# A change to a kernel

A Trainium2 kernel in Tile. Each change is traced through the code before it is run; then its result is given, and at the end why.

## The inputs

From the reference program:

~~~python
D_MODEL = 1024
BATCH = 1
SEQ = 256
DEPTH = 2
GRID_W = 64
CTX_LEN = 256
ROPE_BASE = 10000.0
CONV_K = 5
CHUNK = 64
Q_BLOCK = 128
EPS = 1e-6
N_BRANCH = 4
BRANCH_W = D_MODEL // 2
DIFF_H = 4
DIFF_HD = 64
DIFF_QK = DIFF_H * 2 * DIFF_HD
DIFF_V = DIFF_H * 2 * DIFF_HD
ML_H = 4
ML_DK = 64
ML_DV = 128
ML_QK = 2 * ML_H * ML_DK
ML_V = ML_H * ML_DV
ML_GATES = 4 * ML_H
MLA_H = 4
MLA_Q_RANK = 384
MLA_KV_RANK = 256
MLA_NOPE = 64
MLA_ROPE = 32
MLA_V = 128
SSD_H = 8
SSD_P = 64
SSD_G = 2
SSD_N = 64
D_INNER = SSD_H * SSD_P
SSD_XBC = D_INNER + 2 * SSD_G * SSD_N
SSD_DT = 2 * SSD_H
D_FF = 4 * D_MODEL
DN_ALPHA = (2 * DEPTH) ** 0.25
DN_BETA = (8 * DEPTH) ** -0.25
IN_SPLITS = (DIFF_QK, DIFF_QK, DIFF_V,
             ML_QK, ML_V, ML_V, ML_GATES,
             MLA_Q_RANK, MLA_KV_RANK, MLA_ROPE,
             D_INNER, SSD_XBC, SSD_DT)
IN_COLS = sum(IN_SPLITS)
kernel_name = 'hybrid_gated_diffusion_block'
~~~

The reference program's inputs, by name, type and shape:

~~~text
x: float32 [1, 256, 1024]
c: float32 [1, 1024]
ctx: float32 [1, 256, 1024]
c_ctx: float32 [1024]
w_mod: float32 [2, 1024, 6144]
b_mod: float32 [2, 6144]
w_in: float32 [2, 1024, 5056]
diff_lambda: float32 [2, 4, 64]
diff_subln: float32 [2, 128]
ml_conv_w: float32 [2, 5, 512]
ml_conv_b: float32 [2, 512]
ml_gate_b: float32 [2, 4, 4]
ml_norm: float32 [2, 512]
mla_q_norm: float32 [2, 384]
mla_kv_norm: float32 [2, 256]
mla_w_uq: float32 [2, 384, 384]
mla_w_ukv: float32 [2, 256, 768]
ssd_conv_w: float32 [2, 5, 768]
ssd_conv_b: float32 [2, 768]
ssd_dt_bias: float32 [2, 2, 8]
ssd_a_log: float32 [2, 2, 8]
ssd_d: float32 [2, 8]
ssd_norm: float32 [2, 512]
w_gate: float32 [2, 4, 1024, 1024]
b_gate: float32 [2, 4, 1024]
w_branch: float32 [2, 4, 512, 1024]
w_o: float32 [2, 1024, 1024]
ln1_g: float32 [2, 1024]
ln1_b: float32 [2, 1024]
w_up: float32 [2, 1024, 4096]
b_up: float32 [2, 4096]
w_down: float32 [2, 4096, 1024]
b_down: float32 [2, 1024]
ln2_g: float32 [2, 1024]
ln2_b: float32 [2, 1024]
~~~

## The kernel

This version passes the check below. Parts that the changes do not touch are left out, as marked.

~~~python
import math
from contextlib import ExitStack
import numpy as np
import concourse.bass as bass
import concourse.tile as tile
from concourse import mybir
from concourse._compat import with_exitstack
F32 = mybir.dt.float32
F32R = mybir.dt.float32r
AF = mybir.ActivationFunctionType
ALU = mybir.AluOpType
AX = mybir.AxisListType
PSUM = bass.MemoryType.PSUM
DRAM = bass.MemoryType.DRAM
P = 128
D = 1024
KT = D // P
T = 512
NT = T // P
CTX = 256
L = 2
EPS = 1e-6
ALPHA = (2 * L) ** 0.25
PRIO = 2500
C_BMOD, C_BGATE, C_BUP, C_BDOWN, C_CW, C_CB, C_SUB, C_MLN, C_QN, C_KVN, C_SSN, C_SSD = (
    0, 48, 80, 112, 120, 170, 180, 181, 185, 188, 190, 194)
NC_COLS = 198
R_GB, R_AL = 0, 32
NR = 56
FM_MLQ, FM_MLK, FM_X, FM_B, FM_C, FM_O, FM_Z, FM_Q, FM_K = 0, 2, 4, 8, 9, 10, 14, 18, 22
K_ID, K_MF, K_MB, K_DC, K_DS, K_QC, K_QS, K_E2, K_LS, K_LM, K_GM, K_SG = (
    0, 128, 256, 384, 640, 896, 1152, 1408, 1472, 1600, 1728, 1740)
NK = 1764
class Kern:
    def __init__(self, ctx, tc, ap, dbg=None):
        self.tc, self.nc, self.ap, self.dbg = tc, tc.nc, ap, dbg
        nc = tc.nc
        pool = lambda name, bufs, **kw: ctx.enter_context(tc.tile_pool(name=name, bufs=bufs, **kw))
        self.cst = pool("cst", 1)
        self.raw = pool("raw", 3)
        self.wsp = pool("wsp", 3)
# ... lines 42 to 45 left out
        self.vp = pool("vp", 4)
        self.lp = pool("lp", 17)
# ... lines 48 to 50 left out
        self.mm_ps = pool("mm_ps", 2, space=PSUM)
# ... lines 52 to 54 left out
        self.dram = pool("dramp", 1, space=DRAM)
    def dump(self, name, ap):
        if self.dbg is not None:
            self.dbg(self.nc, name, ap)
    def big(self, dt=F32):
        return self.lp.tile([P, 512], dt, tag="L", name="L")
    def tmp(self, shape=(P, 512), dt=F32):
        return self.tp.tile(list(shape), dt, tag="T", name="T")
    def dt_(self):
        return self.dtp.tile([P, 512], F32, tag="D", name="D")
    def ops(self):
        return self.o_ps.tile([P, 512], F32, tag="O", name="O")
    def small(self, n, dt=F32, p=P):
        return self.sp.tile([p, n], dt, tag="s%d" % n, name="s%d" % n)
    def mm(self):
        return self.mm_ps.tile([P, 512], F32, tag="mm", name="mm")
    def mx(self):
        return self.mx_ps.tile([P, 512], F32, tag="mx", name="mx")
    def br(self, dt=F32R):
        return self.brp.tile([P, 4, 512], dt, tag="br", name="br")
    def soon(self):
        return self.tc.high_priority(offset=PRIO)
    def load(self, src, n):
        nc = self.nc
        self.bg_n += 1
        if self.bg and self.bg_n % self.bg_every == 0:
            self.bg.pop(0)()
        raw = self.raw.tile([P, 1024], F32, tag="raw", name="raw")
        hi = self.wsp.tile([P, 1024], F32R, tag="whi", name="whi")
        lo = self.wsp.tile([P, 1024], F32R, tag="wlo", name="wlo")
        nc.sync.dma_start(raw[:, :n], src)
        with self.soon():
            nc.scalar.activation(hi[:, :n], raw[:, :n], AF.Copy)
            nc.vector.tensor_sub(lo[:, :n], raw[:, :n], hi[:, :n].bitcast(F32))
        return hi, lo
    def split(self, src, hi, lo):
        self.nc.scalar.activation(hi, src, AF.Copy)
        self.nc.vector.tensor_sub(lo, src, hi.bitcast(F32))
    def three(self, ps, a, b, first, last):
        mm = self.nc.tensor.matmul
        mm(ps, a[0], b[0], start=first, stop=False)
        mm(ps, a[0], b[1], start=False, stop=False)
        mm(ps, a[1], b[0], start=False, stop=last)
    def fm(self, w, off, rhs, ps, first=True, last=True, m=P):
        n = len(rhs)
        for k in range(n):
            s = slice(off + k * m, off + (k + 1) * m)
            self.three(ps, (w[0][:, s], w[1][:, s]), rhs[k], first and k == 0, last and k == n - 1)
    def tm(self, src, n, kper, lhs, toks, use):
        ps = {t: self.mx() for t in toks}
# ... lines 105 to 116 left out
    def tm2(self, src, kper, lhs, toks, use):
        nk = len(lhs)
        for half in range(2):
# ... lines 120 to 130 left out
            for t in toks:
                use(t, half, ps[t - t % 2][:, (t % 2) * 256:(t % 2) * 256 + 256])
    def tr(self, out, in_):
        self.nc.tensor.transpose(out, in_, self.ident[: in_.shape[0], : in_.shape[0]])
    def rsqrt(self, out, in_, eps, scale=1.0):
        nc = self.nc
        n = in_.shape[-1]
        t = self.small(n)
        nc.vector.tensor_scalar(t, in_, scale, eps, op0=ALU.mult, op1=ALU.add)
        nc.gpsimd.tensor_tensor(out, t, self.mhalf[:, 0:1].to_broadcast([P, n]), op=ALU.pow)
    def ln_stats(self, x):
        nc = self.nc
        st = self.sp.tile([P, 2, 6], F32, tag="bst", name="bst")
        for i in range(2):
            nc.vector.bn_stats(st[:, i, :], x[:, i * 512:(i + 1) * 512])
        mv = self.small(2)
        nc.vector.bn_aggr(mv, st)
        rs = self.small(1)
        self.rsqrt(rs, mv[:, 1:2], EPS)
        return mv, rs
    def ln_mod(self, x, toks, col_sc, col_sh, l, hdst, stats=None):
        nc = self.nc
        xn = {}
        for t in toks:
            xt = x(t)
            mv, rs = stats[t] if stats else self.ln_stats(xt)
            nm = self.small(1)
            nc.vector.scalar_tensor_tensor(nm, mv[:, 0:1], -1.0, rs, op0=ALU.mult, op1=ALU.mult)
            xn[t] = [self.tmp(), self.tmp()]
            nc.vector.tensor_scalar(xn[t][0], xt[:, 0:512], mv[:, 0:1], rs[:, 0:1], op0=ALU.subtract, op1=ALU.mult)
            nc.scalar.activation(xn[t][1], xt[:, 512:1024], AF.Identity, bias=nm, scale=rs)
        s = toks[0] // 2
        c = slice(s * CTX, (s + 1) * CTX)
        for k in range(KT):
            ps = self.mx()
            for t in toks:
                self.tr(ps[:, t * P:(t + 1) * P], xn[t][k // 4][:, (k % 4) * P:(k % 4 + 1) * P])
            h32 = self.tmp()
            nc.scalar.activation(h32[:, c], ps[:, c], AF.Identity, bias=self.mod(l, col_sh + k, s), scale=self.mod(l, col_sc + k, s))
            self.split(h32[:, c], hdst[k][0][:, c], hdst[k][1][:, c])
    def mod(self, l, c, s):
        return self.modt[l][:, c, s:s + 1]
    def setup(self):
        nc, ap = self.nc, self.ap
        cc = self.cst.tile([P, KT, 2], F32, name="cc")
        nc.sync.dma_start(cc, ap["cond"])
        k = self.cst.tile([P, NK], F32, name="kc")
# ... lines 178 to 181 left out
        self.mhalf = self.cst.tile([P, 1], F32, name="mhalf")
        nc.gpsimd.memset(self.mhalf, -0.5)
        self.cols = self.cst.tile([P, L, NC_COLS], F32, name="cols")
        nc.gpsimd.dma_start(self.cols, ap["cols"])
        self.rows = self.cst.tile([P, L, NR], F32, name="rows")
        nc.gpsimd.dma_start(self.rows, ap["rows"].partition_broadcast(P))
        self.e2 = self.cst.tile([P, 64], F32R, name="e2")
        nc.vector.tensor_copy(self.e2, k[:, K_E2:K_E2 + 64])
        th = self.cst.tile([P, KT, 2], F32, name="cth")
        nc.scalar.activation(th, cc, AF.Tanh, scale=0.5)
        nc.vector.scalar_tensor_tensor(th, th, 1.0, cc, op0=ALU.add, op1=ALU.mult)
        self.ct = self.cst.tile([P, KT, 32], F32, name="ct")
        nc.vector.memset(self.ct, 0.0)
        nc.vector.tensor_scalar(self.ct[:, :, 0:2], th, 0.5, None, op0=ALU.mult)
        self.modt = [self.cst.tile([P, 48, 2], F32, name="modt%d" % l) for l in range(L)]
        self.hb, self.abc, self.nlam, self.subc, self.mlnc, self.dh = [], [], [], [], [], []
        for l in range(L):
# ... lines 199 to 201 left out
            hb = self.cst.tile([P, 32], F32, name="hb%d" % l)
            nc.vector.tensor_scalar(hb, c[:, C_BGATE:C_BGATE + 32], 0.5, None, op0=ALU.mult)
            self.hb.append(hb)
            ab = self.cst.tile([P, 24], F32, name="ab%d" % l)
            nc.scalar.activation(ab, r[:, R_AL:R_AL + 24], AF.Exp)
            self.abc.append(ab)
            lp = self.cst.tile([P, 2, 64], F32, name="lamp%d" % l)
# ... lines 209 to 212 left out
            ls = self.cst.tile([P, 2], F32, name="lams%d" % l)
            nc.vector.reduce_sum(ls, lp, axis=AX.X)
            nc.scalar.activation(ls, ls, AF.Exp)
            nl = self.cst.tile([P, 1], F32, name="nlam%d" % l)
# ... lines 217 to 219 left out
            sc = self.cst.tile([P, 1], F32, name="subc%d" % l)
            nc.vector.tensor_scalar(sc, c[:, C_SUB:C_SUB + 1], 1.0 - lam_init, None, op0=ALU.mult)
            self.subc.append(sc)
            mn = self.cst.tile([P, 4], F32, name="mlnc%d" % l)
            nc.vector.tensor_scalar(mn, c[:, C_MLN:C_MLN + 4], 0.5, None, op0=ALU.mult)
            self.mlnc.append(mn)
            dh = self.cst.tile([P, 4], F32, name="dh%d" % l)
            nc.vector.tensor_scalar(dh, c[:, C_SSD:C_SSD + 4], 0.5, None, op0=ALU.mult)
            self.dh.append(dh)
        self.xdram = self.dram.tile([T, D], F32, name="xdram")
    def mod_steps(self, l, chunks, bank, tile=None):
        nc = self.nc
        st = {}
        def step(k):
            if k == 0:
                st["ps"] = bank()
            raws = []
            for a in range(0, len(chunks), 2):
                if tile is None:
                    raw = self.raw.tile([P, 1024], F32, tag="raw", name="raw")
                    raws += [raw[:, 0:512], raw[:, 512:1024]]
                    nc.sync.dma_start(raw, self.ap["w_mod"][l, k * P:(k + 1) * P, chunks[a] * 512:chunks[a] * 512 + 1024])
                else:
                    for i in range(2):
                        raws.append(tile())
                        nc.sync.dma_start(raws[-1], self.ap["w_mod"][l, k * P:(k + 1) * P, chunks[a + i] * 512:chunks[a + i] * 512 + 512])
            for j in range(len(chunks)):
                nc.tensor.matmul(st["ps"][32 * j:32 * j + 32, :], self.ct[:, k, :], raws[j],
                                 start=k == 0, stop=k == KT - 1, tile_position=(0, 32 * j))
            if k == KT - 1:
                finish()
        def finish():
            n = 32 * len(chunks)
            sb = self.dt_()
            nc.scalar.activation(sb[0:n, :], st["ps"][0:n, :], AF.Copy)
            pt = self.mx()
            for b in range(4):
                self.tr(pt[:, b * P:b * P + n], sb[0:n, b * P:(b + 1) * P])
            for j, ch in enumerate(chunks):
                c0 = 4 * ch
                m = self.modt[l][:, c0:c0 + 4, :]
                nc.vector.tensor_tensor(m, pt.rearrange("p (b r) -> p b r", r=P)[:, :, 32 * j:32 * j + 2],
                                        self.cols[:, l, C_BMOD + c0:C_BMOD + c0 + 4].unsqueeze(2).to_broadcast([P, 4, 2]), op=ALU.add)
                if ch // 2 in (1, 4):
                    nc.vector.tensor_scalar(m, m, 1.0, None, op0=ALU.add)
                elif ch // 2 == 2:
                    nc.vector.tensor_scalar(m, m, 0.5, None, op0=ALU.mult)
        return [lambda k=k: step(k) for k in range(KT)]
    def win_fm(self, l, i, c0=0):
        w = self.load(self.ap["w_in_fm"][l, i], 1024)
        ps = self.mm()
        self.fm(w, 0, [(h[0][:, c0:], h[1][:, c0:]) for h in self.h], ps[:, c0:])
        return ps
    def misc(self, l):
        nc = self.nc
        self.ckv = {}
        g = self.gp.tile([P, NT, 32], F32, name="gts")
        self.gts = g
        self.krt = self.mxkr = None
        kr = self.gp.tile([P, NT, 32], F32, name="krt")
# ... lines 280 to 283 left out
        ss = self.small(4)
        junk = {}
        def use(t, ps):
            nc.vector.tensor_tensor(g[:, t, :], ps[:, 288:320], gb, op=ALU.add)
            nc.scalar.activation(kr[:, t, :], ps[:, 256:288], AF.Copy)
            j = self.dt_()
            nc.scalar.activation(j[:, 0:256], ps[:, 0:256], AF.Square, accum_out=ss[:, t:t + 1])
            nc.scalar.activation(ckv[t // 2][:, t % 2, :], ps[:, 0:256], AF.Copy)
        self.tm(lambda c: self.ap["w_in_ms"][l, c], 320, 2, self.h, range(NT), use)
        rs = self.small(4)
# ... lines 294 to 296 left out
    def tok_major(self, l, name, toks, use):
        self.tm2(lambda half, c: self.ap[name][l, half, c], 4, self.h, toks, use)
    def gates(self, l):
        nc = self.nc
        G = self.gts
        gt = lambda nm: self.gp.tile([P, NT, 24], F32, name=nm)
# ... lines 303 to 318 left out
        AL = self.tmp().rearrange("p (t c) -> p t c", t=NT)
# ... lines 320 to 325 left out
        ps = self.ops()
# ... lines 327 to 329 left out
        AR, IR, CI, SF, M = rt(), rt(), rt(), rt(), rt()
        nc.scalar.activation(AR, ps[0:64, :], AF.Copy)
        nc.scalar.activation(IR, ps[64:128, :], AF.Copy)
        F, B = slice(0, 32), slice(32, 64)
        scan = nc.vector.tensor_tensor_scan
        AS = rt()
# ... lines 336 to 348 left out
        sm = lambda nm: self.gp.tile([64, 4], F32, name=nm)
        ME, TO, MP, DC = sm("gME"), sm("gTO"), sm("gMP"), sm("gDC")
# ... lines 351 to 370 left out
        rhl = self.gp.tile([P, 512], F32R, name="rhl")
# ... lines 372 to 374 left out
        cl = lambda nm: self.gp.tile([P, NT, 64], F32, name=nm)
# ... lines 376 to 391 left out
        Dx = self.gp.tile([64, 12, 4], F32, name="Dx")
        nc.vector.tensor_tensor(Dx, self.kc[0:64, K_GM:K_GM + 12].unsqueeze(2).to_broadcast([64, 12, 4]),
                                DC.unsqueeze(1).to_broadcast([64, 12, 4]), op=ALU.mult)
        ps = self.ops()
        nc.tensor.matmul(ps[:, 0:32], self.kc[0:64, K_LS:K_LS + P], Dx[:, 0:8, :], start=True, stop=True)
        nc.tensor.matmul(ps[:, 32:48], self.kc[0:64, K_LM:K_LM + P], Dx[:, 8:12, :], start=True, stop=True)
        dec = self.gp.tile([P, 48], F32, name="dec")
# ... lines 399 to 401 left out
    ORDER = ((0, 1, 2, 3), (1, 0, 3, 2))
    def conv(self, l, i, ps, c0, silu_out):
        nc = self.nc
        raw = self.dt_()
# ... lines 406 to 419 left out
    def decay_rows(self, row, js):
        nc = self.nc
        ps = self.mx()
        a, b = js[0] * P, (js[-1] + 1) * P
        nc.tensor.matmul(ps[:, a:b], self.e2[:, row:row + 1].to_broadcast([P, P]), self.rhl[:, a:b], start=True, stop=True)
        E = self.tmp()
        for j in js:
            nc.scalar.activation(E[:, j * P:(j + 1) * P], ps[:, j * P:(j + 1) * P], AF.Relu, bias=self.C1[:, j, row:row + 1], scale=-1.0)
        nc.scalar.activation(E[:, a:b], E[:, a:b], AF.Exp, scale=-1.0)
        return E
    def masked(self, S, js, scale, dst):
        n = len(js)
        v = lambda x: x[:, js[0] * P:(js[-1] + 1) * P].rearrange("p (b t) -> p b t", t=P)
        for d in range(2):
            self.nc.vector.scalar_tensor_tensor(v(dst[d]), v(S), scale, self.mask[d].unsqueeze(1).to_broadcast([P, n, P]),
                                                op0=ALU.mult, op1=ALU.mult)
    def mlstm_in(self, l, js, which):
        if which[0] == 0:
            self.qk = []
        for i in which:
            c0 = 0 if (i >= 2 or js[0] == 0) else CTX
            ps = self.win_fm(l, FM_MLQ + i, c0)
            o = self.big()
            self.conv(l, i, ps, c0, o)
            self.qk.append(o)
    def mlstm_v(self, l, js):
        nc = self.nc
        self.mv = {}
        def use(t, half, ps):
            if half == 0:
                self.mv[t] = self.vp.tile([P, 4, 129], F32, tag="v", name="v")
                nc.vector.memset(self.mv[t][:, :, 128:129], 1.0)
            nc.scalar.activation(self.mv[t][:, 2 * half:2 * half + 2, 0:128], ps.rearrange("p (h e) -> p h e", h=2), AF.Copy)
        self.tok_major(l, "w_in_mv", range(NT), use)
    def mlstm(self, l, js):
# ... lines 455 to 467 left out
        for d in range(2):
            prev = None
            for b in self.ORDER[d][:3]:
# ... lines 471 to 479 left out
                st = self.sp.tile([P, 2, 129], F32, tag="st", name="st")
# ... lines 481 to 487 left out
        before = [{self.ORDER[d][i]: state[d][self.ORDER[d][i - 1]] for i in range(1, 4)} for d in range(2)]
        H = {j: self.big() for j in js}
        for h in range(4):
            r0, m = 64 * (h % 2), h // 2
            S = self.mx()
# ... lines 493 to 495 left out
            W = [self.tmp(), self.tmp()]
            self.masked(S, js, 1.0 / 32, W)
            a, b_ = js[0] * P, (js[-1] + 1) * P
            for d in range(2):
                E = self.decay_rows(32 * d + 8 + h, js)
                nc.vector.tensor_tensor(W[d][:, a:b_], E[:, a:b_], W[d][:, a:b_], op=ALU.mult)
            for j in js:
                c = slice(j * P, (j + 1) * P)
                X = self.mx()[:, 0:258].rearrange("p (a e) -> p a e", a=2)
                Y = self.mx()[:, 0:258].rearrange("p (a e) -> p a e", a=2)
# ... lines 506 to 524 left out
    def mlstm_o(self, l, js):
        nc = self.nc
        c0 = js[0] * P
        self.so = so = []
        for i in range(4):
            ps = self.win_fm(l, FM_O + i, c0)
            o = self.big()
            nc.scalar.activation(o[:, c0:], ps[:, c0:], AF.Tanh, scale=0.5)
            nc.vector.tensor_scalar(o[:, c0:], o[:, c0:], 1.0, None, op0=ALU.add)
            so.append(o)
    def mlstm_out(self, l, js):
        nc = self.nc
        so = self.so
        bh, bl = self.br(), self.br()
        v = lambda x: x.rearrange("p (h e) -> p h e", h=4)
        for j0 in js[::2]:
            pair = (j0, j0 + 1)
            rs, hn, pt = {}, {}, {}
            for j in pair:
                ss, rs[j] = self.small(4), self.small(4)
                hn[j] = self.tmp()
                for h in range(4):
                    nc.scalar.activation(hn[j][:, 0:P], self.mH[j][:, h * P:(h + 1) * P], AF.Square, accum_out=ss[:, h:h + 1])
                self.rsqrt(rs[j], ss, EPS, 1.0 / 128)
            for j in pair:
                nc.vector.tensor_tensor(v(hn[j]), v(self.mH[j]), rs[j].unsqueeze(2).to_broadcast([P, 4, P]), op=ALU.mult)
            for j in pair:
                pt[j] = self.mx()
                for h in range(4):
                    self.tr(pt[j][:, h * P:(h + 1) * P], hn[j][:, h * P:(h + 1) * P])
            for j in pair:
                c = slice(j * P, (j + 1) * P)
                for h in range(4):
                    nc.vector.scalar_tensor_tensor(hn[j][:, h * P:(h + 1) * P], pt[j][:, h * P:(h + 1) * P], self.mlnc[l][:, h:h + 1],
                                                   so[h][:, c], op0=ALU.mult, op1=ALU.mult)
                self.split(v(hn[j]), bh[:, :, c], bl[:, :, c])
        return bh, bl
    def ssd_in(self, l, js):
        self.xbc = []
        for i in range(6):
            c0 = 0 if (i < 5 or js[0] == 0) else CTX
            ps = self.win_fm(l, FM_X + i, c0)
            o = self.big()
            self.conv(l, 4 + i, ps, c0, o)
            self.xbc.append(o)
    def ssd(self, l, js):
        nc = self.nc
        xT, BT, CT = self.xbc[0:4], self.xbc[4], self.xbc[5]
        a, b_ = js[0] * P, (js[-1] + 1) * P
        nj = len(js)
        ps = self.mx()
        for t in range(NT):
            self.tr(ps[:, t * P:(t + 1) * P], BT[:, t * P:(t + 1) * P])
        bt = self.big()
        nc.scalar.activation(bt, ps, AF.Copy)
        Sm = []
        for g in range(2):
            S = self.mx()
            for j in js:
                c = slice(j * P, (j + 1) * P)
                nc.tensor.matmul(S[:, c], BT[64 * g:64 * g + 64, c], CT[64 * g:64 * g + 64, c], start=True, stop=True)
            Sm.append([self.big(), self.big()])
            self.masked(S, js, 0.125, Sm[g])
        v = lambda x: x.rearrange("p (b h e) -> p b h e", b=NT, h=2)
        self.sY = []
        for m in range(4):
            g = m // 2
            r = slice(64 * g, 64 * g + 64)
            ps = self.mx()
            for t in range(NT):
                self.tr(ps[:, t * P:(t + 1) * P], xT[m][:, t * P:(t + 1) * P])
            xt = self.tmp()
            nc.scalar.activation(xt, ps, AF.Copy)
            bc = lambda col, i, n: col[:, i, :].unsqueeze(3).to_broadcast([P, n, 2, 64])
            yi = self.tmp()
            seen = set()
            for d in range(2):
                xw = self.tmp()
                nc.vector.tensor_tensor(v(xw), v(xt), self.WS[:, :, 32 * d + 2 * m:32 * d + 2 * m + 2].unsqueeze(3).to_broadcast([P, NT, 2, 64]),
                                        op=ALU.mult)
                od = self.ORDER[d]
                ps = self.mx()
                for i in range(3):
                    b = od[i]
                    nc.tensor.matmul(ps[r, i * P:(i + 1) * P], bt[:, b * P + 64 * g:b * P + 64 * g + 64], xw[:, b * P:(b + 1) * P],
                                     start=True, stop=True, tile_position=(0, 64 * g))
                st = self.sp.tile([P, 3, P], F32, tag="sst", name="sst", bufs=2)
                nc.scalar.activation(st[r], ps[r, 0:384].rearrange("p (a e) -> p a e", a=3), AF.Copy)
                for i in (1, 2):
                    for hh in range(2):
                        e = slice(64 * hh, 64 * hh + 64)
                        dc = self.decs[r, d, 2 * (m % 2) + hh, od[i]:od[i] + 1]
                        nc.vector.scalar_tensor_tensor(st[r, i, e], st[r, i - 1, e], dc, st[r, i, e], op0=ALU.mult, op1=ALU.add)
                ps = self.mx()
                lst = [i for i in range(1, 4) if od[i] in js]
                for i in lst:
                    c = slice(od[i] * P, (od[i] + 1) * P)
                    nc.tensor.matmul(ps[:, c], CT[r, c], st[r, i - 1, :], start=True, stop=True)
                bl = sorted(od[i] for i in lst)
                new = [b for b in bl if b not in seen]
                old = [b for b in bl if b in seen]
                for grp, add in ((new, False), (old, True)):
                    if not grp:
                        continue
                    g0, g1 = grp[0], grp[-1] + 1
                    assert grp == list(range(g0, g1))
                    o = self.tmp() if add else yi
                    nc.vector.tensor_tensor(v(o)[:, g0:g1], v(ps)[:, g0:g1],
                                            self.IA[:, g0:g1, 32 * d + 2 * m:32 * d + 2 * m + 2].unsqueeze(3).to_broadcast([P, g1 - g0, 2, 64]),
                                            op=ALU.mult)
                    if add:
                        nc.vector.tensor_tensor(yi[:, g0 * P:g1 * P], yi[:, g0 * P:g1 * P], o[:, g0 * P:g1 * P], op=ALU.add)
                seen.update(bl)
            W, xd = {}, []
            for d in range(2):
                x_ = self.tmp()
                nc.vector.tensor_tensor(v(x_)[:, js[0]:], v(xt)[:, js[0]:],
                                        self.dt[:, js[0]:, 12 * d + 2 * m:12 * d + 2 * m + 2].unsqueeze(3).to_broadcast([P, nj, 2, 64]), op=ALU.mult)
                xd.append(x_)
                for hh in range(2):
                    E = self.decay_rows(32 * d + 2 * m + hh, js)
                    nc.vector.tensor_tensor(E[:, a:b_], E[:, a:b_], Sm[g][d][:, a:b_], op=ALU.mult)
                    W[d, hh] = E
            ps = self.mx()
            for j in js:
                c = slice(j * P, (j + 1) * P)
                nc.tensor.matmul(ps[:, c], yi[:, c], self.ident, start=True, stop=False)
                for d in range(2):
                    for hh in range(2):
                        nc.tensor.matmul(ps[64 * hh:64 * hh + 64, c], xd[d][:, j * P + 64 * hh:j * P + 64 * hh + 64], W[d, hh][:, c],
                                         start=False, stop=d == 1)
            nc.vector.scalar_tensor_tensor(xT[m][:, a:b_], xT[m][:, a:b_], self.dh[l][:, m:m + 1], ps[:, a:b_], op0=ALU.mult, op1=ALU.add)
            self.sY.append(xT[m])
        self.dump("sY%d" % l, self.sY)
    def ssd_z(self, l, js):
        nc = self.nc
        c0 = js[0] * P
        Y = self.sY
        for m in range(4):
            ps = self.win_fm(l, FM_Z + m, c0)
            th = self.dt_()
            nc.scalar.activation(th[:, c0:], ps[:, c0:], AF.Tanh, scale=0.5)
            nc.vector.scalar_tensor_tensor(th[:, c0:], th[:, c0:], 1.0, ps[:, c0:], op0=ALU.add, op1=ALU.mult)
            nc.vector.tensor_tensor(Y[m][:, c0:], Y[m][:, c0:], th[:, c0:], op=ALU.mult)
    def ssd_out(self, l, js):
        nc = self.nc
        Y = self.sY
        bh, bl = self.br(), self.br()
        v2 = lambda x: x.rearrange("p (g e) -> p g e", g=2)
        v4 = lambda x: x.rearrange("p (h e) -> p h e", h=4)
        for j0 in js[::2]:
            pair = (j0, j0 + 1)
            rs, yn, pt = {}, {}, {}
            for j in pair:
                c = slice(j * P, (j + 1) * P)
                pt[j] = self.mx()
                for m in range(4):
                    self.tr(pt[j][:, m * P:(m + 1) * P], Y[m][:, c])
                ss, rs[j] = self.small(2), self.small(2)
                yn[j] = self.tmp()
                for g in range(2):
                    nc.scalar.activation(yn[j][:, 0:256], pt[j][:, 256 * g:256 * g + 256], AF.Square, accum_out=ss[:, g:g + 1])
                self.rsqrt(rs[j], ss, 4 * EPS, 1.0 / 256)
            for j in pair:
                nc.vector.tensor_tensor(v2(yn[j]), v2(pt[j]), rs[j].unsqueeze(2).to_broadcast([P, 2, 256]), op=ALU.mult)
            for j in pair:
                pt[j] = self.mx()
                for m in range(4):
                    self.tr(pt[j][:, m * P:(m + 1) * P], yn[j][:, m * P:(m + 1) * P])
            for j in pair:
                c = slice(j * P, (j + 1) * P)
                nc.vector.tensor_tensor(v4(yn[j]), v4(pt[j]), self.cols[:, l, C_SSN:C_SSN + 4].unsqueeze(2).to_broadcast([P, 4, P]), op=ALU.mult)
                self.split(v4(yn[j]), bh[:, :, c], bl[:, :, c])
        return bh, bl
    def rope(self, src, dst, cos, sin, half, p=P):
        nc = self.nc
        rot = self.dt_()[:p, 0:256]
        perm = [i ^ half for i in range(32)]
        nc.vector.stream_shuffle(rot, src, perm)
        nc.vector.tensor_tensor(rot, rot, sin[:p], op=ALU.mult)
        nc.vector.tensor_tensor(src, src, cos[:p], op=ALU.mult)
        for o, r in dst:
            nc.vector.tensor_tensor(o, src[r], rot[r], op=ALU.add)
    def diff_k(self, l, js):
        nc = self.nc
        cos, sin = self.kc[:, K_DC:K_DC + 256], self.kc[:, K_DS:K_DS + 256]
        self.dk = []
        for i in range(4):
            ps = self.win_fm(l, FM_K + i)
            o = self.big()
            nc.scalar.activation(o[:, 0:CTX], ps[:, 0:CTX], AF.Copy)
            r = self.dt_()[:, 0:256]
            nc.scalar.activation(r, ps[:, CTX:], AF.Copy)
            self.rope(r, [(o[:, CTX:], slice(0, P))], cos, sin, 16)
            self.dk.append(o)
    def diff_q(self, l, js):
        nc = self.nc
        cos, sin = self.kc[:, K_DC:K_DC + 256], self.kc[:, K_DS:K_DS + 256]
        self.dq = []
        c0 = js[0] * P
        for i in range(4):
            ps = self.win_fm(l, FM_Q + i, c0)
            o = self.big()
            if c0 == 0:
                nc.scalar.activation(o[:, 0:CTX], ps[:, 0:CTX], AF.Copy, scale=0.125)
            r = self.dt_()[:, 0:256]
            nc.scalar.activation(r, ps[:, CTX:], AF.Copy, scale=0.125)
            self.rope(r, [(o[:, CTX:], slice(0, P))], cos, sin, 16)
            self.dq.append(o)
    def diff_v(self, l, js):
        self.dv = self.values(lambda half, c: self.ap["w_in_v"][l, half, c], 4, self.h)
    def values(self, src, kper, lhs):
        out = {}
        def use(t, half, ps):
            if half == 0:
                out[t] = self.vp.tile([P, 4, 129], F32, tag="v", name="v").rearrange("p a b -> p (a b)")[:, 0:512]
            self.nc.scalar.activation(out[t][:, 256 * half:256 * half + 256], ps, AF.Copy)
        self.tm2(src, kper, lhs, range(NT), use)
        return out
    def softmax(self, q, k, nk, ssum):
        nc = self.nc
        S = self.mx()
        nc.tensor.matmul(S[:, 0:nk], q, k, start=True, stop=True)
        nm = self.small(1)
        nc.vector.reduce_max(nm, S[:, 0:nk], axis=AX.X, negate=True)
        Pm = self.tmp()
        nc.scalar.activation(Pm[:, 0:nk], S[:, 0:nk], AF.Exp, bias=nm, accum_out=ssum)
        return Pm
    def attend(self, Pm, nk, v, out, h):
        nc = self.nc
        pt = self.mx()
        nb = nk // P
        for b in range(nb):
            self.tr(pt[:, b * P:(b + 1) * P], Pm[:, b * P:(b + 1) * P])
        aT = self.big()
        nc.scalar.activation(aT[:, 0:nk], pt[:, 0:nk], AF.Copy)
        for b in range(nb):
            nc.tensor.matmul(out, aT[:, b * P:(b + 1) * P], v[b][:, h * P:(h + 1) * P], start=b == 0, stop=b == nb - 1)
    def diff(self, l, js):
        nc = self.nc
        bh, bl = self.br(), self.br()
        v4 = lambda x: x.rearrange("p (h e) -> p h e", h=4)
        for j in js:
            c = slice(j * P, (j + 1) * P)
            nk = CTX if j < 2 else T
            O = self.ops()
            for h in range(4):
                sm = self.small(2)
                Ps = []
                for cc in range(2):
                    r = slice(64 * cc, 64 * cc + 64)
                    Ps.append(self.softmax(self.dq[h][r, c], self.dk[h][r, 0:nk], nk, sm[:, cc:cc + 1]))
                nc.vector.reciprocal(sm, sm)
                nc.vector.tensor_tensor(sm[:, 1:2], sm[:, 1:2], self.nlam[l], op=ALU.mult)
                nc.vector.tensor_scalar(Ps[1][:, 0:nk], Ps[1][:, 0:nk], sm[:, 1:2], None, op0=ALU.mult)
                nc.vector.scalar_tensor_tensor(Ps[0][:, 0:nk], Ps[0][:, 0:nk], sm[:, 0:1], Ps[1][:, 0:nk], op0=ALU.mult, op1=ALU.add)
                self.attend(Ps[0], nk, self.dv, O[:, h * P:(h + 1) * P], h)
            ss, rs, jk = self.small(4), self.small(4), self.tmp()
            for h in range(4):
                nc.scalar.activation(jk[:, 0:P], O[:, h * P:(h + 1) * P], AF.Square, accum_out=ss[:, h:h + 1])
            self.rsqrt(rs, ss, EPS, 1.0 / 128)
            nc.vector.tensor_tensor(v4(jk), v4(O), rs.unsqueeze(2).to_broadcast([P, 4, P]), op=ALU.mult)
            ps = self.mx()
            for h in range(4):
                self.tr(ps[:, h * P:(h + 1) * P], jk[:, h * P:(h + 1) * P])
            nc.scalar.activation(bh[:, :, c], v4(ps), AF.Copy, scale=self.subc[l])
            nc.vector.scalar_tensor_tensor(bl[:, :, c], v4(ps), self.subc[l], bh[:, :, c].bitcast(F32), op0=ALU.mult, op1=ALU.subtract)
        return bh, bl
    def mla_cq(self, l, js):
        nc = self.nc
        qT = [self.accp.tile([P, 512], F32R, tag="acc%d" % m, name="qT") for m in range(6)]
        qn = [(qT[2 * m], qT[2 * m + 1]) for m in range(3)]
        def use(t, ps):
            ss, rs, jk = self.small(1), self.small(1), self.dt_()
            nc.scalar.activation(jk[:, 0:384], ps[:, 0:384], AF.Square, accum_out=ss)
            self.rsqrt(rs, ss, EPS, 1.0 / 384)
            nc.scalar.activation(jk[:, 0:384], ps[:, 0:384], AF.Copy, scale=rs)
            pt = self.mx()
            for m in range(3):
                self.tr(pt[:, m * P:(m + 1) * P], jk[:, m * P:(m + 1) * P])
            for m in range(3):
                col = self.cols[:, l, C_QN + m:C_QN + m + 1]
                cs = slice(t * P, (t + 1) * P)
                nc.scalar.activation(qn[m][0][:, cs], pt[:, m * P:(m + 1) * P], AF.Copy, scale=col)
                nc.vector.scalar_tensor_tensor(qn[m][1][:, cs], pt[:, m * P:(m + 1) * P], col, qn[m][0][:, cs].bitcast(F32),
                                               op0=ALU.mult, op1=ALU.subtract)
        self.tm(lambda c: self.ap["w_in_cq"][l, c], 384, 2, self.h, js, use)
        self.qn = qn
    def mla_in(self, l, js):
# ... lines 814 to 829 left out
        ps = self.mx()
# ... lines 831 to 845 left out
        for m in range(3):
# ... lines 847 to 852 left out
            else:
                t = self.dt_()
                nc.scalar.activation(t[:, c0:], ps[:, c0:], AF.Copy, scale=sc)
                self.rope(t[:, CTX:], [(t[:, CTX:], slice(0, P))], cos, sin, 8)
                for h in range(4):
                    nc.vector.tensor_copy(self.cq[h][64:96, c0:], t[32 * h:32 * h + 32, c0:])
    def mla(self, l, js):
        nc = self.nc
        bh, bl = self.br(), self.br()
        v4 = lambda x: x.rearrange("p (h e) -> p h e", h=4)
        for j in js:
            c = slice(j * P, (j + 1) * P)
            nk = CTX if j < 2 else T
            O = self.ops()
            sm = self.small(4)
            for h in range(4):
                Pm = self.softmax(self.cq[h][0:96, c], self.ck[h][0:96, 0:nk], nk, sm[:, h:h + 1])
                self.attend(Pm, nk, self.cv, O[:, h * P:(h + 1) * P], h)
            nc.vector.reciprocal(sm, sm)
            o = self.tmp()
            nc.vector.tensor_tensor(v4(o), v4(O), sm.unsqueeze(2).to_broadcast([P, 4, P]), op=ALU.mult)
            ps = self.mx()
            for h in range(4):
                self.tr(ps[:, h * P:(h + 1) * P], o[:, h * P:(h + 1) * P])
            self.split(v4(ps), bh[:, :, c], bl[:, :, c])
        return bh, bl
    def merge(self, l, i, br, c, first, last):
        nc = self.nc
        bh, bl = br
        rb = [(bh[:, k, c], bl[:, k, c]) for k in range(4)]
        rh = [(h[0][:, c], h[1][:, c]) for h in self.h]
        for m2 in range(4):
            wb = self.load(self.ap["w_branch"][l, i, m2], 1024)
            for mm in range(2):
                m = 2 * m2 + mm
                wg = self.load(self.ap["w_gate"][l, i, m], 1024)
                pg = self.mm()
                self.fm(wg, 0, rh, pg[:, c])
                t = self.dt_()
                with self.soon():
                    nc.scalar.activation(t[:, c], pg[:, c], AF.Tanh, scale=0.5, bias=self.hb[l][:, 8 * i + m:8 * i + m + 1])
                pb = self.mm()
                self.fm(wb, 512 * mm, rb, pb[:, c])
                with self.soon():
                    if first:
                        nc.vector.scalar_tensor_tensor(self.acc[m][:, c], t[:, c], 1.0, pb[:, c], op0=ALU.add, op1=ALU.mult)
                    else:
                        nc.vector.scalar_tensor_tensor(t[:, c], t[:, c], 1.0, pb[:, c], op0=ALU.add, op1=ALU.mult)
                        nc.vector.tensor_tensor(self.acc[m][:, c], self.acc[m][:, c], t[:, c], op=ALU.add)
                if last:
                    if len(self.mg) < KT:
                        self.mg.append((self.big(F32R), self.big(F32R)))
                    hi, lo = self.mg[m]
                    self.split(self.acc[m][:, c], hi[:, c], lo[:, c])
    def residual(self, yT, x, toks):
        nc = self.nc
        nxt = yT(0)
        for half in range(2):
            ps = {t: self.mx() for t in toks}
            for mm in range(4):
                y = nxt
                if 4 * half + mm < 7:
                    nxt = yT(4 * half + mm + 1)
                for t in toks:
                    self.tr(ps[t][:, mm * P:(mm + 1) * P], y[:, t * P:(t + 1) * P])
            for t in toks:
                xs = x(t)[:, half * 512:(half + 1) * 512]
                nc.vector.scalar_tensor_tensor(xs, xs, ALPHA, ps[t], op0=ALU.mult, op1=ALU.add)
    def ln_params(self, l, i):
        g = []
        for a in range(2):
            for b in range(2):
                t = self.vp.tile([P, 4, 129], F32, tag="v", name="v").rearrange("p a b -> p (a b)")[:, 0:512]
                self.nc.gpsimd.dma_start(t, self.ap["ln"][l, i, a, b * 512:(b + 1) * 512].partition_broadcast(P))
                g.append(t)
        return g
    def ln_affine(self, x, g):
        nc = self.nc
        mv, rs = self.ln_stats(x)
        sm = self.small(2)
        for i in range(2):
            xi = x[:, i * 512:(i + 1) * 512]
            nc.vector.scalar_tensor_tensor(xi, xi, mv[:, 0:1], g[i], op0=ALU.subtract, op1=ALU.mult)
            nc.vector.scalar_tensor_tensor(xi, xi, rs[:, 0:1], g[2 + i], op0=ALU.mult, op1=ALU.add, accum_out=sm[:, i:i + 1])
        return sm
    def ln_again(self, x, sm):
        nc = self.nc
        mu, nm, rs = self.small(1), self.small(1), self.small(1)
        nc.vector.tensor_scalar(mu, sm[:, 0:1], sm[:, 1:2], 1.0 / D, op0=ALU.add, op1=ALU.mult)
        nc.vector.tensor_scalar(nm, mu, -1.0, None, op0=ALU.mult)
        ss = self.small(2)
        for i in range(2):
            j = self.tmp()
            nc.scalar.activation(j, x[:, i * 512:(i + 1) * 512], AF.Square, bias=nm, accum_out=ss[:, i:i + 1])
        nc.vector.tensor_tensor(rs, ss[:, 0:1], ss[:, 1:2], op=ALU.add)
        r = self.small(1)
        self.rsqrt(r, rs, EPS, 1.0 / D)
        return mu, r
    def alloc_h(self):
        return [(self.hp.tile([P, 512], F32R, tag="h", name="h", bufs=16), self.hp.tile([P, 512], F32R, tag="h", name="h", bufs=16))
                for _ in range(KT)]
    def load_x(self, l, streams, eng):
        out = {}
        for s in streams:
            x = self.brp.tile([P, 2, D], F32, tag="br", name="x")
            if l == 0:
                src = self.ap["ctx"] if s == 0 else self.ap["x"]
            else:
                src = self.xdram[s * CTX:(s + 1) * CTX, :]
            eng.dma_start(x, src.rearrange("(t p) d -> p t d", p=P))
            out[s] = x
        return lambda t: out[t // 2][:, t % 2, :]
    def mixers(self, l, js, late):
        if l == 0:
            self.misc(l)
            self.mla_cq(l, js)
            self.mla_in(l, js)
            self.mlstm_in(l, js, (0, 1, 2, 3))
        else:
            self.mla_cq(l, js)
            self.mlstm_o(l, js)
            late()
            self.mlstm_in(l, js, (0, 1))
            self.misc(l)
            self.mlstm_in(l, js, (2,))
            self.mla_in(l, js)
            self.mlstm_in(l, js, (3,))
        self.gates(l)
        bC = self.mla(l, js)
        self.dump("bC%d" % l, bC[0])
        self.ssd_in(l, js)
        self.mlstm_v(l, js)
        self.mlstm(l, js)
        self.acc = [self.accp.tile([P, 512], F32, tag="acc%d" % m, name="acc") for m in range(KT)]
        self.mg = []
        if l == 0:
            self.bg, self.bg_every = self.mod_steps(0, (4, 5, 6, 7), self.ops) + self.mod_steps(0, (8, 9, 10, 11), self.ops), 2
        c = slice(js[0] * P, T)
        self.merge(l, 2, bC, c, True, False)
        if l == 0:
            self.mlstm_o(l, js)
        bB = self.mlstm_out(l, js)
        self.dump("bB%d" % l, bB[0])
        self.ssd(l, js)
        self.diff_k(l, js)
        self.merge(l, 1, bB, c, False, False)
        self.diff_q(l, js)
        self.diff_v(l, js)
        self.ssd_z(l, js)
        bD = self.ssd_out(l, js)
        self.dump("bD%d" % l, bD[0])
        assert not self.bg
        bA = self.diff(l, js)
        self.dump("bA%d" % l, bA[0])
        self.merge(l, 3, bD, c, False, False)
        return bA
    def scaled(self, l, src, col, s):
        y = self.dt_()
        c = slice(s * CTX, (s + 1) * CTX)
        with self.soon():
            self.nc.scalar.activation(y[:, c], src[:, c], AF.Copy, scale=self.mod(l, col, s))
        return y
    def wo(self, l, m, s):
        c = slice(s * CTX, (s + 1) * CTX)
        w = self.load(self.ap["w_o"][l, m], 1024)
        ps = self.mm()
        self.fm(w, 0, [(a[:, c], b[:, c]) for a, b in self.mg], ps[:, c])
        return self.scaled(l, ps, 16 + m, s)
    def up(self, l, ch, m, us, c):
# ... lines 1022 to 1024 left out
        ps = self.mm()
        self.fm(w, 0, [(h[0][:, c], h[1][:, c]) for h in self.h], ps[:, c])
        u = self.dt_()
        if len(us) <= m:
            us.append((self.big(F32R), self.big(F32R)))
        hi, lo = us[m]
        with self.soon():
            nc.scalar.activation(u[:, c], ps[:, c], AF.Relu, bias=self.cols[:, l, C_BUP + mu:C_BUP + mu + 1])
            nc.vector.tensor_tensor(u[:, c], u[:, c], u[:, c], op=ALU.mult)
            self.split(u[:, c], hi[:, c], lo[:, c])
    def down(self, l, ch, m, us, c):
        nc = self.nc
        w = self.load(self.ap["w_down"][l, ch, m], 1024)
        ps = self.mm()
        self.fm(w, 0, [(a[:, c], b[:, c]) for a, b in us], ps[:, c])
        acc = self.acc[m]
        with self.soon():
            if ch == 0:
                nc.scalar.activation(acc[:, c], ps[:, c], AF.Identity, bias=self.cols[:, l, C_BDOWN + m:C_BDOWN + m + 1])
            else:
                nc.vector.tensor_tensor(acc[:, c], acc[:, c], ps[:, c], op=ALU.add)
        return acc
    def layer(self, l, late):
        nc = self.nc
        streams = [1, 0] if l < L - 1 else [1]
        js = [0, 1, 2, 3] if l < L - 1 else [2, 3]
        c0 = js[0] * P
        sl = lambda s: slice(s * CTX, (s + 1) * CTX)
        bA = self.mixers(l, js, late)
        x = self.load_x(l, streams, nc.gpsimd)
        g1 = self.ln_params(l, 0)
        toks = lambda s: (2 * s, 2 * s + 1)
        def out_proj(s):
            self.residual(lambda m: self.wo(l, m, s), x, toks(s))
            return {t: self.ln_again(x(t), self.ln_affine(x(t), g1)) for t in toks(s)}
        for i, s in enumerate(streams):
            self.merge(l, 0, bA, sl(s), False, True)
            if i > 0:
                h = self.alloc_h()
                self.ln_mod(x, toks(streams[0]), 32, 24, l, h, st)
            st = out_proj(s)
        if len(streams) == 1:
            h = self.alloc_h()
        self.ln_mod(x, toks(s), 32, 24, l, h, st)
        self.h = h
        if l + 1 < L:
            self.bg = sum((self.mod_steps(l + 1, tuple(range(4 * g, 4 * g + 4)), self.ops, self.tmp) for g in range(3)), [])
            bg, self.bg = self.bg, []
        for ch in range(3):
            us = []
            if ch == 1 and l + 1 < L:
                self.bg, self.bg_every = bg, 1
            for cs in ([sl(s) for s in streams] if ch == 0 else [slice(c0, T)]):
                for m in range(8):
                    self.up(l, ch, m, us, cs)
# ... lines 1080 to 1083 left out
        if l + 1 < L:
            h = self.alloc_h()
        for i, s in enumerate(streams):
            for m in range(8):
                self.up(l, 3, m, us, sl(s))
# ... lines 1089 to 1116 left out
    late = None
    for l in range(layers):
        late = k.layer(l, late)
def _fm(w, m=P):
    s = w.shape[:-2]
    K, M = w.shape[-2:]
    w = w.reshape(s + (K // P, P, M // m, m))
    n = len(s)
    w = w.transpose(tuple(range(n)) + (n + 2, n + 1, n, n + 3))
    return np.ascontiguousarray(w).reshape(s + (M // m, P, K // P * m))
def _tm(w, kper):
    s = w.shape[:-2]
    K, N = w.shape[-2:]
    w = w.reshape(s + (K // P // kper, kper, P, N))
    n = len(s)
    w = w.transpose(tuple(range(n)) + (n, n + 2, n + 1, n + 3))
    return np.ascontiguousarray(w).reshape(s + (K // P // kper, P, kper * N))
def _tm2(w, kper):
    return np.stack([_tm(w[..., 0:256], kper), _tm(w[..., 256:512], kper)], 1)
def _rope_tables(d, pos, reps):
    half = d // 4
    inv = (np.float32(10000.0) ** (-np.arange(half, dtype=np.float32) * np.float32(2.0) / np.float32(2 * half))).astype(np.float32)
    row = np.repeat(np.arange(4, dtype=np.float32), 64)
    col = np.tile(np.arange(64, dtype=np.float32), 4)
    c, s = [], []
    for p in (row, col):
        ang = (p[:, None] * inv[None, :]).astype(np.float32)
        c += [np.cos(ang).T, np.cos(ang).T]
        s += [-np.sin(ang).T, np.sin(ang).T]
    return np.tile(np.concatenate(c), (reps, 1)), np.tile(np.concatenate(s), (reps, 1))
def _consts():
# ... lines 1148 to 1163 left out
    k[:, K_SG:K_SG + 24] = np.tile(np.concatenate([np.ones(8), -np.ones(4)]), 2)[None, :]
# ... lines 1165 to 1192 left out
    cb = np.concatenate([g["ml_conv_b"], g["ssd_conv_b"]], -1)
# ... lines 1194 to 1203 left out
def kernel(**inputs):
    import concourse.bacc as bacc
    from concourse.bass_utils import run_bass_kernel_spmd
    nc = bacc.Bacc("TRN2", target_bir_lowering=False, num_devices=1)
    arrays = arrays_of(inputs)
    ap = {n: nc.dram_tensor(n, v.shape, mybir.dt.from_np(v.dtype), kind="ExternalInput").ap() for n, v in arrays.items()}
    ap["out"] = nc.dram_tensor("out", (256, D), F32, kind="ExternalOutput").ap()
    with tile.TileContext(nc) as tc:
        program(tc, ap)
    r = run_bass_kernel_spmd(nc, [arrays], core_ids=[0])
    return r.results[0]["out"].reshape(1, 256, D)
~~~

## The check

Each version is built for the chip and then run in the instruction-level simulator with its race detector on. The run must end, and the outputs must be finite and agree with the reference within bounds. A version can fail by a data race, a semaphore race, a deadlock, NaN or inf, wrong values, a read of memory that it has not written, or a refusal by the build. The simulator fills memory that was never written with NaN and refuses most reads of bytes that still belong to an earlier tile. Tile gives a tile its slot at its first write; tiles of one tag take their slots in the order in which the code first writes them, while other ready work may be reordered; a deadlock over slots is found when the kernel is built.

## Change 1, to the kernel above

~~~diff
--- before.py
+++ after.py
@@ -577,19 +577,18 @@
             self.tr(ps[:, t * P:(t + 1) * P], BT[:, t * P:(t + 1) * P])
         bt = self.big()
         nc.scalar.activation(bt, ps, AF.Copy)
-        Sm = []
-        for g in range(2):
-            S = self.mx()
-            for j in js:
-                c = slice(j * P, (j + 1) * P)
-                nc.tensor.matmul(S[:, c], BT[64 * g:64 * g + 64, c], CT[64 * g:64 * g + 64, c], start=True, stop=True)
-            Sm.append([self.big(), self.big()])
-            self.masked(S, js, 0.125, Sm[g])
         v = lambda x: x.rearrange("p (b h e) -> p b h e", b=NT, h=2)
         self.sY = []
         for m in range(4):
             g = m // 2
             r = slice(64 * g, 64 * g + 64)
+            if m % 2 == 0:
+                S = self.mx()
+                for j in js:
+                    c = slice(j * P, (j + 1) * P)
+                    nc.tensor.matmul(S[:, c], BT[r, c], CT[r, c], start=True, stop=True)
+                Sm = [self.big(), self.big()]
+                self.masked(S, js, 0.125, Sm)
             ps = self.mx()
             for t in range(NT):
                 self.tr(ps[:, t * P:(t + 1) * P], xT[m][:, t * P:(t + 1) * P])
@@ -643,7 +642,7 @@
                 xd.append(x_)
                 for hh in range(2):
                     E = self.decay_rows(32 * d + 2 * m + hh, js)
-                    nc.vector.tensor_tensor(E[:, a:b_], E[:, a:b_], Sm[g][d][:, a:b_], op=ALU.mult)
+                    nc.vector.tensor_tensor(E[:, a:b_], E[:, a:b_], Sm[d][:, a:b_], op=ALU.mult)
                     W[d, hh] = E
             ps = self.mx()
             for j in js:
@@ -762,7 +761,6 @@
             nc.tensor.matmul(out, aT[:, b * P:(b + 1) * P], v[b][:, h * P:(h + 1) * P], start=b == 0, stop=b == nb - 1)
     def diff(self, l, js):
         nc = self.nc
-        bh, bl = self.br(), self.br()
         v4 = lambda x: x.rearrange("p (h e) -> p h e", h=4)
         for j in js:
             c = slice(j * P, (j + 1) * P)
@@ -779,17 +777,26 @@
                 nc.vector.tensor_scalar(Ps[1][:, 0:nk], Ps[1][:, 0:nk], sm[:, 1:2], None, op0=ALU.mult)
                 nc.vector.scalar_tensor_tensor(Ps[0][:, 0:nk], Ps[0][:, 0:nk], sm[:, 0:1], Ps[1][:, 0:nk], op0=ALU.mult, op1=ALU.add)
                 self.attend(Ps[0], nk, self.dv, O[:, h * P:(h + 1) * P], h)
-            ss, rs, jk = self.small(4), self.small(4), self.tmp()
+            ss, rs, o = self.small(4), self.small(4), self.big()
             for h in range(4):
-                nc.scalar.activation(jk[:, 0:P], O[:, h * P:(h + 1) * P], AF.Square, accum_out=ss[:, h:h + 1])
+                nc.scalar.activation(o[:, 0:P], O[:, h * P:(h + 1) * P], AF.Square, accum_out=ss[:, h:h + 1])
             self.rsqrt(rs, ss, EPS, 1.0 / 128)
-            nc.vector.tensor_tensor(v4(jk), v4(O), rs.unsqueeze(2).to_broadcast([P, 4, P]), op=ALU.mult)
+            nc.vector.tensor_tensor(v4(o), v4(O), rs.unsqueeze(2).to_broadcast([P, 4, P]), op=ALU.mult)
+            self.dn[j] = o
+    def diff_out(self, l, s):
+        nc = self.nc
+        b = self.br().rearrange("p a (b e) -> p a b e", b=2).rearrange("p a b e -> p (a b) e")
+        hi, lo = b[:, 0:4, :], b[:, 4:8, :]
+        v4 = lambda x: x.rearrange("p (h e) -> p h e", h=4)
+        for i in range(2):
+            c = slice(i * P, (i + 1) * P)
+            o = self.dn[2 * s + i]
             ps = self.mx()
             for h in range(4):
-                self.tr(ps[:, h * P:(h + 1) * P], jk[:, h * P:(h + 1) * P])
-            nc.scalar.activation(bh[:, :, c], v4(ps), AF.Copy, scale=self.subc[l])
-            nc.vector.scalar_tensor_tensor(bl[:, :, c], v4(ps), self.subc[l], bh[:, :, c].bitcast(F32), op0=ALU.mult, op1=ALU.subtract)
-        return bh, bl
+                self.tr(ps[:, h * P:(h + 1) * P], o[:, h * P:(h + 1) * P])
+            nc.scalar.activation(hi[:, :, c], v4(ps), AF.Copy, scale=self.subc[l])
+            nc.vector.scalar_tensor_tensor(lo[:, :, c], v4(ps), self.subc[l], hi[:, :, c].bitcast(F32), op0=ALU.mult, op1=ALU.subtract)
+        return hi, lo
     def mla_cq(self, l, js):
         nc = self.nc
         qT = [self.accp.tile([P, 512], F32R, tag="acc%d" % m, name="qT") for m in range(6)]
@@ -876,12 +883,13 @@
                 self.tr(ps[:, h * P:(h + 1) * P], o[:, h * P:(h + 1) * P])
             self.split(v4(ps), bh[:, :, c], bl[:, :, c])
         return bh, bl
-    def merge(self, l, i, br, c, first, last):
+    def merge(self, l, i, br, c, first=False, last=False, part=range(4)):
         nc = self.nc
         bh, bl = br
-        rb = [(bh[:, k, c], bl[:, k, c]) for k in range(4)]
+        cb = slice(0, CTX) if bh.shape[2] == CTX else c
+        rb = [(bh[:, k, cb], bl[:, k, cb]) for k in range(4)]
         rh = [(h[0][:, c], h[1][:, c]) for h in self.h]
-        for m2 in range(4):
+        for m2 in part:
             wb = self.load(self.ap["w_branch"][l, i, m2], 1024)
             for mm in range(2):
                 m = 2 * m2 + mm
@@ -988,24 +996,26 @@
         if l == 0:
             self.bg, self.bg_every = self.mod_steps(0, (4, 5, 6, 7), self.ops) + self.mod_steps(0, (8, 9, 10, 11), self.ops), 2
         c = slice(js[0] * P, T)
-        self.merge(l, 2, bC, c, True, False)
+        self.merge(l, 2, bC, c, True)
         if l == 0:
             self.mlstm_o(l, js)
         bB = self.mlstm_out(l, js)
         self.dump("bB%d" % l, bB[0])
         self.ssd(l, js)
         self.diff_k(l, js)
-        self.merge(l, 1, bB, c, False, False)
         self.diff_q(l, js)
         self.diff_v(l, js)
+        self.merge(l, 1, bB, c, part=(0, 1))
         self.ssd_z(l, js)
+        self.dn = {}
+        jd = js[-2:] + js[:-2]
+        self.diff(l, jd[:1])
+        self.merge(l, 1, bB, c, part=(2, 3))
         bD = self.ssd_out(l, js)
         self.dump("bD%d" % l, bD[0])
         assert not self.bg
-        bA = self.diff(l, js)
-        self.dump("bA%d" % l, bA[0])
-        self.merge(l, 3, bD, c, False, False)
-        return bA
+        self.diff(l, jd[1:])
+        self.merge(l, 3, bD, c)
     def scaled(self, l, src, col, s):
         y = self.dt_()
         c = slice(s * CTX, (s + 1) * CTX)
@@ -1050,7 +1060,7 @@
         js = [0, 1, 2, 3] if l < L - 1 else [2, 3]
         c0 = js[0] * P
         sl = lambda s: slice(s * CTX, (s + 1) * CTX)
-        bA = self.mixers(l, js, late)
+        self.mixers(l, js, late)
         x = self.load_x(l, streams, nc.gpsimd)
         g1 = self.ln_params(l, 0)
         toks = lambda s: (2 * s, 2 * s + 1)
@@ -1058,7 +1068,7 @@
             self.residual(lambda m: self.wo(l, m, s), x, toks(s))
             return {t: self.ln_again(x(t), self.ln_affine(x(t), g1)) for t in toks(s)}
         for i, s in enumerate(streams):
-            self.merge(l, 0, bA, sl(s), False, True)
+            self.merge(l, 0, self.diff_out(l, s), sl(s), last=True)
             if i > 0:
                 h = self.alloc_h()
                 self.ln_mod(x, toks(streams[0]), 32, 24, l, h, st)
~~~

### Trace

1. The diff, hunk by hunk.
- `ssd`: the score block moves into the `m` loop under `if m % 2 == 0`; `Sm` becomes one pair of "L" tiles, made at m=0 and m=2.
- The weight product reads `Sm[d]` in place of `Sm[g][d]`.
- `diff`: no "br" tiles; the normalised output goes to `o = self.big()` (tag "L") and is kept in `self.dn[j]`.
- `diff_out(l, s)`: new; one "br" tile viewed as [P, 8, 256], transposes through an "mx" bank, hi and lo written.
- `merge`: defaults, `part`, and column slice `cb` for 256-wide operands.
- `mixers`: merge 1 is split in two around `ssd_z` and a one-block `diff`; the other blocks follow `ssd_out`; nothing is returned.
- `layer`: `self.diff_out(l, s)` is called in the stream loop, with `last=True`.

2. `ssd` scores. At m=0, g=0 and r=0:64; at m=2, g=1 and r=64:128. These are the old slices `64 * g:64 * g + 64`. For m=1 and m=3 the pair of the preceding even m is still bound, and it has the same g. BT and CT are not overwritten: the loop's final `scalar_tensor_tensor` writes only `xT[m]`, that is `xbc[0:4]`. `Sm[d]` is masked for d=0 and d=1 by `self.masked(S, js, 0.125, Sm)`. Values hold.

3. "L" slots around `ssd` in layer 0, where `self.lp = pool("lp", 17)`. Live at most: `xbc` 6, `mH` 4, `so` 4, `bt` 1, first `Sm` 2, which is 17. The second pair needs two releases. `mlstm_out` precedes it in the code and ends all reads of `mH` and `so`, and the first pair ends at m=1. The old code wrote both pairs before the loop, so pressure here falls.

4. Does `diff_out` index its view correctly? `br()` is [P, 4, 512]; splitting 512 into 2 by 256 and joining (a b) gives strides 512 and 256 over counts 4 and 2, which is uniform, so [P, 8, 256]. `hi` is 0:4 and `lo` is 4:8, disjoint halves. With i=0 and 1, columns 0:128 and 128:256 are filled from `self.dn[2 * s + i]`. In `merge`, `bh.shape[2] == CTX` holds only for this view, and `cb = slice(0, CTX)` matches `sl(s)` in width. The other branches have 512 there and keep `c`. Closed.

5. Engine legality. The transposes read SBUF `o` and the fp32 identity and write PSUM. The scalar activation and the vector instruction read `v4(ps)`, one PSUM tensor, and write SBUF. The Trainium skill (PSUM) allows VectorE one PSUM tensor input; the second tensor, `hi[:, :, c].bitcast(F32)`, is in SBUF. In `diff`, `o[:, 0:P]` is junk for Square, then `v4(o)` is wholly rewritten from `O` before any read. Legal and written.

6. Is `assert not self.bg` still met? With `bg_every` 2, 16 steps need about 32 loads. Merge 2 gives 4+8=12, `mlstm_o` 4, `diff_k` 4, `diff_q` 4, both halves of merge 1 give 12, `ssd_z` 4: 40 without `diff_v`, whose loads in `tm2` are left out. All still precede the assert. Closed.

7. Order in `mixers`. `self.dn = {}` stands before the first `diff`. In layer 0, `jd = [2, 3, 0, 1]`; `diff` runs for 2, then 3, 0, 1. `dq`, `dk`, `dv` are written before. Merge 1 parts (0, 1) and (2, 3) cover m=0..7 once each, after merge 2 has written `acc` with `first` true. "L" at the early `diff`: `sY` 4, `dk` 4, `dq` 4, `o` 1, a few `aT`: about 14, and `aT` rolls. Fine.

8. What holds "L" at the end of `mixers` in layer 0? `dn[0..3]`, 4 tiles, each still to be read by `diff_out`. `dk`, `dq` and `aT` are finished when `diff` ends; `sY` ends at `ssd_out`. Previously nothing of the diff branch stayed in "L": its result sat in two "br" tiles.

9. What does the last merge ask of "L"? `self.mg.append((self.big(F32R), self.big(F32R)))` runs until `len(self.mg)` is KT = 8, so 16 tiles, all in the i=0 trip with s=1. Each is read by `wo` for every m, in both streams, as `for a, b in self.mg`; the s=0 merge also writes the other half of the same tiles. None is released before the s=0 `out_proj`.

10. Count by hand, layer 0, `streams = [1, 0]`. Trip i=0: `diff_out(l, 1)` reads `dn[2]` and `dn[3]`, which then free. `dn[0]` and `dn[1]` remain: 2 slots. `merge` writes `mg[0]`..`mg[6]`: 14 more, total 16. `mg[7]` hi takes slot 17. `mg[7]` lo needs an 18th while the pool has 17. It can start only when `dn[0]` or `dn[1]` is released.

11. Can `diff_out(l, 0)` run early and release them? Its readers are `self.tr(ps[...], o[...])` into `ps = self.mx()`. In code order it comes in trip i=1, after `st = out_proj(1)`. `residual` there makes "mx" tiles `ps = {t: self.mx() for t in toks}` and first writes them by transposing `yT(m)`. That y is `wo(l, m, s)`, whose `fm` reads all eight pairs of `mg`, including `mg[7]` lo. Tiles of the tag "mx" are first written in code order, so the "mx" bank of `diff_out(l, 0)` cannot be written before those of `residual`.

12. The cycle: `mg[7]` lo waits for the release of `dn[0]` or `dn[1]`; that waits for the transposes in `diff_out(l, 0)`; their "mx" tile stands behind `residual`'s; those wait for `wo`, which needs `mg[7]` lo. The number of "mx" banks, on a left-out line, does not enter, since first-write order alone makes the link. Reordering cannot break it.

13. Remaining places. Layer 1 has `streams = [1]`, and its single `diff_out` frees both `dn` tiles before `mg` needs all 16. The "br" order, two `x` tiles and then one tile per stream, asks no more in total than the old pair plus `x`; the pool's size is left out. The first instance, in layer 0, decides.

14. Weighing: the slice, value and legality checks close. The one fault is certain on every schedule: 16 `mg` tiles plus `dn[0]` and `dn[1]` need 18 of 17 "L" slots, with the release behind the consumer of the last tile. The forecast is a slot deadlock, found when the kernel is built.

Verdict before the run: it deadlocks (chance of passing: 4 in 100).

### Result

The version deadlocked.

~~~text
DeadlockException: Deadlock detected!
Tile v_10154 (needed by I-10155, InstDMACopy from kernel.py::934) is waiting for a slot of tag 'v' (without tag= or offset=, a tile's tag is its name) of pool 'vp' (bufs=4); all of that tag's slots are held by v_5854, v_5856, v_5858, v_5860.
Tile whi_6423 (needed by I-6426, InstActivation from kernel.py::87) is waiting for a slot of tag 'whi' (without tag= or offset=, a tile's tag is its name) of pool 'wsp' (bufs=3); all of that tag's slots are held by whi_6318, whi_6353, whi_6388.
Tile L_6314 (needed by I-6316, InstTensorTensor from kernel.py::92) is waiting for a slot of tag 'L' (without tag= or offset=, a tile's tag is its name) of pool 'lp' (bufs=17); all of that tag's slots are held by L_5325, L_5433, L_5931, L_5932, L_5983, L_5984, L_6041, L_6042, L_6093, L_6094, L_6151, L_6152, L_6203, L_6204, L_6261, L_6262, L_6313.
Tile raw_6531 (needed by I-6534, InstDMACopy from kernel.py::85) is waiting for a slot of tag 'raw' (without tag= or offset=, a tile's tag is its name) of pool 'raw' (bufs=3); all of that tag's slots are held by raw_6422, raw_6457, raw_6496.
Tile mm_6393 (needed by I-6394, InstMatmult from kernel.py::95) is waiting for a slot of tag 'mm' (without tag= or offset=, a tile's tag is its name) of pool 'mm_ps' (bufs=2); all of that tag's slots are held by mm_6323, mm_6358.
If the tiles on a line above must be live at the same time, raise bufs= for their tag or give some of them another tag.
  line 1221, in kernel: with tile.TileContext(nc) as tc:
~~~

## Trying a fix

Steps 10 to 12 found it: L_6314 is the low half of mg[7]; the 17 holders match 15 mg tiles and, likely as L_5325 and L_5433, dn[0] and dn[1]. Both streams' diff_out must precede the mg tiles; before load_x, the old "br" order stays.

~~~diff
--- before.py
+++ after.py
@@ -1062,4 +1062,5 @@
         sl = lambda s: slice(s * CTX, (s + 1) * CTX)
         self.mixers(l, js, late)
+        bA = {s: self.diff_out(l, s) for s in streams}
         x = self.load_x(l, streams, nc.gpsimd)
         g1 = self.ln_params(l, 0)
@@ -1069,5 +1070,5 @@
             return {t: self.ln_again(x(t), self.ln_affine(x(t), g1)) for t in toks(s)}
         for i, s in enumerate(streams):
-            self.merge(l, 0, self.diff_out(l, s), sl(s), last=True)
+            self.merge(l, 0, bA[s], sl(s), last=True)
             if i > 0:
                 h = self.alloc_h()
~~~

Every dn tile now has its last reader before the first mg tile, so mg needs 16 of 17 slots of "L". The transposes no longer stand behind residual. In layer 0 the two "br" outputs take the place of the old bA pair before x; layer 1 takes one fewer. The left-out pool sizes and a later slot fault hidden by this one remain risks, but the printed order adds no wait that the old one lacked. Chance of passing: 88 in 100.

The patched version passed the check.

The run confirms that 17 "L" slots suffice once both `diff_out` calls precede the `mg` tiles, and that no further fault is reported; the patched version was not run on a chip. The patch cures the fault for the check and keeps the change. It gives up making stream 0's output just before its merge: that "br" tile is held through stream 1's trip. Whether placing it before `load_x` was needed is not proven. The try's words that the printed order adds no wait go too far: the first writes of the `x` tiles now stand behind both `diff_out` tiles in the order of "br", and `mg` tiles still wait for "L" slots that `dn` tiles release. Neither wait closes a cycle in this run.

## Why change 1 failed

The rule is the check's own slot rule: tiles of one tag are first written in code order, and a slot frees only after the tile's last access. So a tile cannot wait for a reader that stands, through another tag's order, behind the tile's own consumer.

Before the change the result of `diff` sat in two "br" tiles, so no result of that branch held an "L" slot while the sixteen `mg` tiles were written; its `dk`, `dq` and `aT` tiles in "L" had their last readers inside `diff`.

On a chip. The build stops while the instructions are being ordered, so no program exists and nothing reaches a chip.

The trace in hindsight. Steps 8 to 12 decided it, and they hold; the result settles the count on "L". It does not print the "mx" order of step 11, which rests on the stated rule for first writes. Step 6 reaches 40 loads against 32 without those of `diff_v`. Step 13 leaves the size of the "br" pool open; the patched version passes with both `diff_out` tiles made before the `x` tiles.

To carry over. When a change moves a kept result into a tag shared with another long-lived set, add both sets against `bufs` at the last allocation of the second. Where the sum exceeds `bufs`, check that the readers whose releases are needed do not wait, through data or the first-write order of a tag, for a consumer of the tile that still needs a slot. A later place in the code alone is no fault, since ready work may be reordered.
